# A change to a kernel

A Trainium2 kernel in raw Bass. Each change is traced through the code before it is run; then its result is given, and at the end why.

## The inputs

From the reference program:

~~~python
D_MODEL = 1024
BATCH = 1
SEQ = 512
DEPTH = 2
GRID_W = 64
CTX_LEN = 256
HEAD_DIM = 64
ROPE_THETA = 10000.0
Q_BLOCK = 128
MLA_HEADS = 8
MLA_Q_RANK = 256
MLA_KV_RANK = 128
MLA_NOPE = 64
MLA_ROPE = 32
MLA_V = 64
SWA_HEADS = 8
SWA_KV_HEADS = 2
SWA_GROUP = SWA_HEADS // SWA_KV_HEADS
WINDOW = 128
DIFF_HEADS = D_MODEL // (2 * HEAD_DIM)
D_FF = 2816
ALPHA = (2 * DEPTH) ** 0.25
BETA = (8 * DEPTH) ** -0.25
LN_EPS = 1e-5
RMS_EPS = 1e-6
NEG_INF = -1e30
N_EVEN = (DEPTH + 1) // 2
N_ODD = DEPTH // 2
EVEN_Q_SIZES = (MLA_Q_RANK, SWA_HEADS * HEAD_DIM)
EVEN_KV_SIZES = (MLA_KV_RANK, MLA_ROPE, SWA_KV_HEADS * HEAD_DIM, SWA_KV_HEADS * HEAD_DIM)
EVEN_Q_COLS = sum(EVEN_Q_SIZES)
EVEN_IN = EVEN_Q_COLS + sum(EVEN_KV_SIZES)
EVEN_OUT = MLA_HEADS * MLA_V + SWA_HEADS * HEAD_DIM
DIFF_QK_COLS = DIFF_HEADS * 2 * HEAD_DIM
ODD_IN = 3 * DIFF_QK_COLS
ODD_OUT = DIFF_HEADS * 2 * HEAD_DIM
DEPTH_2 = 1
SSM_WIDTH = D_MODEL // 2
SSM_GROUP = 16
SSM_STATE = 64
DT_MIN = 1e-3
def setup_inputs(seed=0):
    out = dict(first_inputs(seed))
    for name, value in second_inputs(seed + 1).items():
        if name != "x":
            out[name + "_2"] = value
    return out
def setup_inputs(seed=0):
    import zlib
    import numpy as np
    out = dict(_drawn_inputs(seed))
    spreads = {}
    factors = {'b_mod': 7.227,
     'ln1_g': 2.992,
     'ln1_b': 2.835,
     'ln2_g': 3.077,
     'ffn_conv_b': 8.0,
     'mla_q_norm': 8.0,
     'mla_w_qb': 5.814,
     'mla_kv_norm': 8.0,
     'swa_sink': 31.842,
     'diff_lam_q1': 8.0,
     'diff_lam_k1': 5.751,
     'diff_lam_q2': 38.0,
     'diff_lam_k2': 64.0,
     'diff_subln_g': 64.0,
     'mix_norm_g_2': 2.919,
     'ssm_lam_re_2': 200.0,
     'q_norm_g_2': 29.467,
     'k_norm_g_2': 30.691,
     'cmp_pe_2': 12.269,
     'ffn_norm_g_2': 13.573,
     'ln2_b': 4.091,
     'ssm_lam_im_2': 42.776,
     'ssm_b_re_2': 57.928,
     'ssm_b_im_2': 57.464,
     'ssm_c_re_2': 57.408,
     'ssm_c_im_2': 57.296,
     'ssm_log_dt_2': 44.368}
    for name, (base, spread) in spreads.items():
        noise = np.random.default_rng([zlib.crc32(name.encode()), seed]).standard_normal(out[name].shape)
        drawn = base * np.exp(spread * noise) if base else spread * noise
        out[name] = jnp.asarray(drawn.astype(out[name].dtype))
    for name, factor in factors.items():
        out[name] = (out[name] * factor).astype(out[name].dtype)
    return out
~~~

## The kernel

This version passes the check below. Parts that the changes do not touch are left out, as marked.

~~~python
import math
from contextlib import ExitStack
import numpy as np
import concourse.bass as bass
from concourse import mybir
F32 = mybir.dt.float32
F32R = mybir.dt.float32r
I32 = mybir.dt.int32
ALU = mybir.AluOpType
ACT = mybir.ActivationFunctionType
AX_X = mybir.AxisListType.X
P = 128
D = 1024
KD = D // P
S, L = 512, 256
# ... lines 16 to 19 left out
HD = 64
# ... lines 21 to 32 left out
NSA_H = 8
# ... lines 34 to 37 left out
HALF = 12
# ... lines 39 to 58 left out
def mod1_chunks(half, m, down=False):
    if down:
        step = HALF - 1 + m if half == 0 else None
    else:
        step = m - 1 if half == 0 else m - 1 + KD
    steps_ = MF - 1 + KD
    return range(0) if step is None or step < 0 else range(48 * step // steps_, 48 * (step + 1) // steps_)
IN2 = ([("u", m) for m in range(4)] + [("cb", m) for m in range(4)]
       + [(w, m) for m in range(4) for w in ("cc", "cx")]
# ... lines 68 to 75 stand in the diff
CHUNKS = S // STEP
TURNED_AT = {14: (3, 2), 15: (1,), 17: (0,)}
EARLY = 2 * KD
def mod_steps():
    steps, given = [], {0: EARLY, 1: 0}
    def step(where, layer, n):
# ... lines 82 to 84 left out
    for n in range(9):
        step(("even", n), 0, 1)
    for n in range(1, 24):
        step(("swa", n), 0, 1)
    for half, ms in halves():
        for down, tiles_ in ((False, ms), (True, range(KD if half == 0 else 0))):
            for m in tiles_:
                if mod1_chunks(half, m, down):
                    step(("ffn", half, down, m), 1, len(mod1_chunks(half, m, down)))
    step(("ffn", 1, True, 0), 1, 0)
# ... lines 95 to 102 left out
    for key in IN2:
# ... lines 104 to 122 left out
    at, out = 0, {}
# ... lines 124 to 129 left out
def build(nc, io, known):
# ... lines 131 to 136 left out
    with ExitStack() as ctx:
        def sb(name, shape, dt=F32):
            return ctx.enter_context(nc.sbuf_tensor(name, shape, dt))
        X = sb("X", [P, KD, T])
# ... lines 141 to 144 left out
        Y = sb("Y", [P, Y_N])
# ... lines 146 to 158 left out
        PSA = ctx.enter_context(nc.psum_tensor("PSA", [P, PS_RING, 1024], F32))
        PSF = PSA[:].rearrange("p a b -> p (a b)")
        PS = [PSA[:, i, :] for i in range(PS_RING)] + [PSF[:, 3584:4096], PSF[:, 3072:3584],
                                                       PSF[:, 512:1024], PSF[:, 1536:2048],
                                                       PSF[:, 2560:3072]]
        PAIR_T = PSF[:, 2048:3584]
        def const(name, rows=slice(0, P)):
            a, n = C_AT[name]
            return C[rows, a:a + n]
        def par(name, lo=0, n=None, rows=slice(0, P)):
            a, m = P_AT[name]
            return PR[rows, a + lo:a + lo + (m - lo if n is None else n)]
# ... lines 171 to 194 left out
        cmp_weights = sem("cmp_weights")
# ... lines 196 to 204 left out
        head_columns_set = sem("head_columns_set")
        head_squared = sem("head_squared")
        input_ready = sem("input_ready")
        kcmp_normed = sem("kcmp_normed")
# ... lines 209 to 223 left out
        qk_squared = sem("qk_squared")
# ... lines 225 to 237 left out
        psum_filled = [sem(f"psum_filled{i}") for i in range(len(PS))]
        psum_drained = [sem(f"psum_drained{i}") for i in range(len(PS))]
# ... lines 240 to 242 left out
        def one(name, key=None):
            given[name] = given.get(name, 0) + 1
            known[name, key] = given[name]
            return 1
        def value(name, key=None):
            return known.get((name, key), 1)
        def take(key, at=None):
            if at is None:
                given["jobs"] = given.get("jobs", -1) + 1
                at = given["jobs"] % PS_RING
            given["slot", at] = given.get(("slot", at), 0) + 1
            known["job", key] = (at, given["slot", at])
        def slot(key):
            return known.get(("job", key), (0, 1))[0]
        def turn(key):
            return known.get(("job", key), (0, 1))[1]
# ... lines 259 to 262 left out
        def w_last_job(key, *chunk):
            known["chunk", w_index[chunk]] = ("job", key)
# ... lines 265 to 284 left out
        def part(buf, at, *dims):
            n = int(np.prod(dims))
            v = buf[:, at:at + n]
            if len(dims) == 1:
                return v
            names = "abcd"[:len(dims)]
            return v.rearrange(f"p ({' '.join(names)}) -> p {' '.join(names)}",
                               **dict(zip(names, dims)))
# ... lines 293 to 316 left out
        MEANS = {T: part(Y, 16896, P), S: HTMP[:, 0, S:S + P]}
        ROOTS = {T: part(Y, 17024, P), S: HTMP[:, 0, S + P:T]}
        ROOTS2, MIX_SUM = HTMP[:, 1, S:S + P], HTMP[:, 1, S + P:T]
        SQUARES = {"ln1_0": (part(Y, 10240, KD, S), part(Y, 8192, KD, L)),
# ... lines 321 to 325 left out
        for m, at, rest in ((4, 0, 7680), (5, 2048, 8192), (6, 4096, 8704), (7, 10240, 17664)):
# ... lines 327 to 333 left out
        for chunk, buf, at in ((("up", 0, 1), YS, 12288), (("gate", 0, 2), YS, 14336),
                               (("diff_in", 3), YS, 10240), (("diff_in", 4), YS, 12288),
                               (("up", 1, 1), HS, 8192), (("gate", 1, 2), HS, 10240),
                               (("in2", "u", 3), YS, 0), (("in2", "cb", 0), YS, 2048),
                               (("up", 2, 1), YS, 16384), (("gate", 2, 2), YS, 12288)):
# ... lines 339 to 352 left out
        QN = part(Y, 0, 4, S)
# ... lines 354 to 357 left out
        XKV = part(Y, 5120, 2, 16, 32)
# ... lines 359 to 363 left out
        OB = part(Y, 8192, STEP - 1, 2, SSM_T, 32)
        OBJ = [OB[:, j] for j in range(STEP - 1)] + [part(Y, 0, 2, SSM_T, 32)]
# ... lines 366 to 371 stand in the diff
        ETMP = part(C, spare + S, S)
# ... lines 373 to 375 left out
        HK = part(Y, 16128, 2, 32)
        KCS = part(Y, 16192, 64)
        KC = part(Y, 16256, 32)
        GT = part(Y, 16288, 4, 24)
        SSMW = part(Y, 16384, 4, SSM_T, 32)
        BB = SSMW[:, 0:2]
        BP = {3: BB, 2: part(H32, 8192, 2, SSM_T, 32), 1: part(H32, 9216, 2, SSM_T, 32)}
# ... lines 383 to 386 left out
        NP = [part(Y, at, 1024) for at in (8192, 9216, 10240, 14848)]
        NPT = (part(Y, 11264, 1024), part(Y, 13824, 1024))
        PC = part(Y, 12288, 4, 8, 16)
        PCT = part(Y, 12800, S)
        VC = part(Y, 13312, 8, HD)
# ... lines 392 to 526 left out
        def _(pe):
            def mm(out, lhsT, rhs, first, last):
                return pe.matmul(out, lhsT, rhs, start=first, stop=last)
# ... lines 530 to 684 left out
            def column_sums(key, what, r, ks):
                lo, n, _ = norm_ranges(key)[r]
                q = n // 4
                for k in ks:
                    if k == 0:
                        fixed((key, what, r), 5)
                    if what == "mean":
                        tile_ = made_by(key, r, k)
                        pe.wait_ge(psum_drained[slot(tile_)], turn(tile_))
                        src = X[:, k, lo:lo + n]
                    else:
                        pe.wait_ge(squared, value("squared", (key, r, k)))
                        src = SQUARES[key][r][:, k, :]
# ... lines 698 to 709 left out
            def spread(key, what, r):
# ... lines 711 to 713 left out
                if what == "mean":
                    pe.wait_ge(psum_drained[5], turn((key, "mean", r)))
                    src = MEANS[whole(key)]
                elif what == "inverse":
                    pe.wait_ge(inverted, value("inverted", (key, r)))
                    src = ROOTS[whole(key)]
                else:
                    pe.wait_ge(second_inverted, value("second_inverted", (key, r)))
                    src = ROOTS2
# ... lines 723 to 726 left out
            def two_passes(key, run, first, then):
# ... lines 728 to 730 left out
                for m in ms:
                    run(m, 0, None)
                    if m == ms[0]:
                        pe.wait_ge(psum_drained[3], given["slot", 3])
                        if key == "ln2_1":
                            fixed(("mix_constant",), 4)
                            pe.wait_ge(mix_sums, value("mix_sums", "constant"))
                            mm(PS[4][:, 0:1], const("m1024"), eps[:, 2:3], True, True).then_inc(psum_filled[4], 1)
# ... lines 739 to 761 left out
            def rotate(key, src, name="rot64", rows=slice(0, P)):
# ... lines 763 to 766 left out
                mm(ps[rows, 0:S], const(name, rows), src, True, True).then_inc(psum_filled[slot((key, "rot"))], 1)
            def pair_attention(units, score, values):
# ... lines 769 to 782 left out
                def transposes(u, n):
# ... lines 784 to 788 left out
                    for t in range(2):
                        pe.wait_ge(psum_drained[slot((u, "scores", t))], turn((u, "scores", t)))
                        rows = pair_rows(u, n, t)
# ... lines 792 to 795 left out
                def output(u, n):
# ... lines 797 to 810 left out
                    inverse = pair_stat(n)[2]
# ... lines 812 to 1117 left out
            def chunk_inputs(q):
                keys = [("bu", q, h) for h in range(2)]
# ... lines 1120 to 1125 left out
                for ri in range(2):
                    for j in range(STEP):
                        for r in range(4):
                            key, rows = keys[r // 2], slice(32 * r, 32 * r + 32)
# ... lines 1130 to 1134 left out
            def lag_kernels():
# ... lines 1136 to 1140 left out
                for later in range(2):
                    if later:
                        pe.wait_ge(observed, value("observed", 2))
                    for q in range(4):
                        for ri in range(2):
                            for r in range(4):
                                i, rows = 4 * q + r, slice(32 * r, 32 * r + 32)
# ... lines 1148 to 1151 left out
                                else:
                                    ins = mm(half[:, q // 2, :], BB[:, ri, i, :], SSMW[:, 2 + ri, i, :],
                                             ri == 0, ri == 1)
                ins.then_inc(psum_filled[slot(key)], 1)
            def read_out(q):
                key = ("y", q)
                pe.wait_ge(kernels_ready, value("kernels_ready"))
                take(key)
# ... lines 1160 to 1162 left out
                for l in range(STEP):
                    mm(ps[:, :, l:STEP], lag_kernel(l, q), u[:, :, 0:STEP - l], l == 0, False)
                pe.wait_ge(observed, value("observed", 3))
                pe.wait_ge(states_ready, value("states_ready", q))
                for j in range(STEP):
                    for ri in range(2):
                        for r in range(4):
                            ins = mm(ps[32 * r:32 * r + 32, 1:CHUNKS, j], OBJ[j][:, ri, 4 * q + r, :],
                                     XB[q % 2][:, ri, r * CHUNKS:(r + 1) * CHUNKS - 1],
                                     False, j == STEP - 1 and ri == 1)
# ... lines 1173 to 1201 stand in the diff
                    pe.wait_ge(psum_drained[slot(key)], turn(key) - 1)
                pe.wait_ge(head_columns_set, value("head_columns_set"))
                for j in jobs:
                    pe.wait_ge(qk_squared, value("qk_squared", QK_JOBS[j]))
                for q in range(4):
                    for g, j in enumerate(jobs):
                        ins = mm(PS[slot(key)][32 * g:32 * g + 32, 0:P], PICK[:, 30 - 2 * q:62 - 2 * q],
                                 QSQ[:, j % 4, q * P:(q + 1) * P], q == 0, q == 3)
                ins.then_inc(psum_filled[slot(key)], 1)
            def norm_spread(which, jobs, ats):
                pe.wait_ge(head_inverse_ready, value("head_inverse_ready", which))
                for at in ats:
                    key = ("inverse", which, at)
                    take(key, at)
                    if turn(key) > 1:
# ... lines 1217 to 1223 stand in the diff
                            out = PS[at][:, (g % 2) * S + q * P:(g % 2) * S + q * P + P]
                            for h in range(2):
                                c = 32 * g + 2 * q + h
                                ins = mm(out[HD * h:HD * h + HD, :],
                                         const("ident", rows)[:, c:c + 1].broadcast_to((32, HD)),
                                         HEAD_ROOTS[rows, which, :], True, True)
                    ins.then_inc(psum_filled[at], 1)
# ... lines 1231 to 1259 stand in the diff
                pe.wait_ge(cmp_weights, value("cmp_weights"))
                take(key, 5)
# ... lines 1262 to 1264 left out
                for i in range(4):
                    ins = pe.transpose(ps[:, i * P:(i + 1) * P],
                                       PC[:, i, :, :].rearrange("p a b -> p (a b)"), const("ident"))
                ins.then_inc(psum_filled[slot(key)], 1)
            def values_and_gates(between):
# ... lines 1270 to 1279 stand in the diff
                    w = parts(chunk, VG_N)
                    for t in range(4):
                        key = ("vg_out", t // 2)
                        for k in range(3 if c < 2 else 2):
                            x = [HS2[:, a, 3 * c + k, t * P:(t + 1) * P] for a in range(2)]
                            at = (t % 2) * S
                            ins = products(PS[slot(key)][:, at:at + VG_N], x, (w[:, 0, k], w[:, 1, k]),
# ... lines 1287 to 1292 stand in the diff
                    else:
                        w_last_job(("vg_out", 1), *chunk)
# ... lines 1295 to 1304 stand in the diff
                if n % 4 == 3 and n < 12:
                    chunk_inputs(n // 4 + 1)
                if n == 3:
# ... lines 1308 to 1323 stand in the diff
            def nsa_scores(u, n):
                _, p, i, b = u
                key = (u, "scores")
                if n < 2:
                    keys = ("inverse", 1, 0)
                    pe.wait_ge(psum_drained[slot(keys)], turn(keys))
                take(key, n % 2)
                if turn(key) > 1:
                    pe.wait_ge(psum_drained[slot(key)], turn(key) - 1)
                for t in range(2):
                    r = slice(HD * t, HD * t + HD)
                    ins = mm(PS[slot(key)][:, t * S:t * S + nsa_width(u)], QN[r, p, i * P:(i + 1) * P],
                             (KSL, KWN)[b][r, 0:nsa_width(u)], True, True)
                ins.then_inc(psum_filled[slot(key)], 1)
            def nsa_turn(u, n):
                key, i = (u, "turned"), u[2]
                take(key, 2)
# ... lines 1341 to 1343 left out
                for t in range(2):
                    for c in range(i + 1):
                        at = (t * (i + 1) + c) * P
                        ins = pe.transpose(PS[slot(key)][:, at:at + P],
                                           NP[n % 4][:, t * S + c * P:t * S + c * P + P], const("ident"))
                ins.then_inc(psum_filled[slot(key)], 1)
            def nsa_output(u, n):
                _, p, i, b = u
                key = ("nsa_out", p)
                if i == b == 0:
                    take(key, 4 + p % 2)
                    if turn(key) > 1:
                        pe.wait_ge(psum_drained[slot(key)], turn(key) - 1)
                outs = [PS[slot(key)][HD * t:HD * t + HD, i * P:(i + 1) * P] for t in range(2)]
                if b == 0:
                    for t in range(2):
                        mm(outs[t], VC[:, 2 * p + t, :], PCT[:, i * P:(i + 1) * P], True, False)
                pe.wait_ge(psum_drained[slot((u, "turned"))], turn((u, "turned")))
                for c in range(i + 1):
                    for t in range(2):
                        at = (t * (i + 1) + c) * P
                        ins = mm(outs[t], (VSL, VWN)[b][:, c, t * HD:(t + 1) * HD],
                                 NPT[n % 2][:, at:at + P], False, b == 1 and c == i)
                if i == 3 and b:
                    ins.then_inc(psum_filled[slot(key)], 1)
# ... lines 1369 to 1375 stand in the diff
                if n == 4:
                    pe.wait_ge(psum_drained[slot(("cmp_turned",))], turn(("cmp_turned",)))
# ... lines 1378 to 1401 left out
        def _(act):
            def link(ins):
                n = steps["act_step"] = steps["act_step"] + 1
                ins.then_inc(act_step, 1)
                act.wait_ge(act_step, n)
            def copy_out(key, dst, rows=slice(0, P), lo=0, n=T, scale=1.0, func=ACT.Copy):
                act.wait_ge(psum_filled[slot(key)], turn(key))
                ps = PS[slot(key)]
                act.activation(dst, ps[rows, lo:lo + n], func, scale=scale).then_inc(psum_drained[slot(key)], 1)
            def root(key, dst, n, which, scale=1.0, rows=slice(0, P)):
                act.wait_ge(psum_filled[slot(key)], turn(key))
                ps = PS[slot(key)]
                act.activation(dst, ps[rows, 0:n], ACT.Sqrt, bias=eps[rows, which:which + 1],
                               scale=scale).then_inc(psum_drained[slot(key)], 1)
# ... lines 1416 to 1430 left out
            def round_input(key, k, src, dst):
                act.wait_ge(input_made, value("input_made", (key, k)))
                act.activation(dst, src, ACT.Copy).then_inc(input_rounded, one("input_rounded", (key, k)))
            def norm_of(key):
# ... lines 1435 to 1463 left out
                def spread_inverse(r):
                    act.wait_ge(psum_drained[5 if r else 4], turn((key, "spread", "inverse", r)))
# ... lines 1466 to 1566 left out
            def feed_forward(f, n):
                for half, ms in halves():
# ... lines 1569 to 1572 left out
                    for m in ms:
# ... lines 1574 to 1578 left out
                        if f < 2:
                            act.activation(gc, ps[:, 0:n], ACT.Identity,
                                           scale=par("conv_w", f * 66 + 22 + m, 1),
                                           bias=par("conv_b", f * 22 + m, 1)).then_inc(gate_begun, one("gate_begun", (f, m)))
# ... lines 1583 to 1727 left out
            def in2(key):
# ... lines 1729 to 1737 left out
                elif what == "q2":
                    if m == 0:
                        act.wait_ge(psum_filled[slot(("y", 3))], turn(("y", 3)))
                    copy_out(key, QN[:, m, :], n=S)
                elif what in ("ksel", "kwin"):
                    copy_out(key, {"ksel": KSL, "kwin": KWN}[what], n=S)
                more_weights(("in2",) + key)
            def keep_kernels():
# ... lines 1746 to 1748 left out
                for r in range(4):
                    rows = slice(32 * r, 32 * r + 32)
                    ins = act.activation(later[rows, :, :, 32 * r:32 * r + 32], ps[rows], ACT.Copy)
                ins.then_inc(psum_drained[slot(("lags",))], 1)
            def values_and_gates():
                for j in range(2):
                    key = ("vg_out", j)
                    act.wait_ge(psum_filled[slot(key)], turn(key))
                    ps = PS[slot(key)][:].rearrange("p (t c) -> p t c", t=2)
                    act.activation(VSL[:, 2 * j:2 * j + 2, :], ps[:, :, 0:P], ACT.Copy)
# ... lines 1759 to 1777 stand in the diff
                act.activation(QSQ[:, j % 4, :], QN[:, m, :] if what == "q2" else {"ksel": KSL, "kwin": KWN}[what],
                               ACT.Square).then_inc(qk_squared, one("qk_squared", QK_JOBS[j]))
            def keep_compressed():
                act.wait_ge(psum_filled[slot(("kcmp",))], turn(("kcmp",)))
                ps = PS[slot(("kcmp",))]
                act.activation(KCS[:, 0:32], ps[:, 0:32], ACT.Square).then_inc(kcmp_squared, one("kcmp_squared"))
                copy_out(("kcmp",), KC, n=32)
            for key in IN2[:4]:
# ... lines 1786 to 1796 stand in the diff
                if 16 <= n < 19:
                    square_of(n - 15)
                if n == 3:
                    keep_kernels()
# ... lines 1801 to 1817 stand in the diff
                    key, w = (u, "turned"), nsa_width(u)
# ... lines 1819 to 1856 left out
        def _(pool):
            def link(ins):
                n = steps["pool_step"] = steps["pool_step"] + 1
                ins.then_inc(pool_step, 1)
                pool.wait_ge(pool_step, n)
# ... lines 1862 to 1882 left out
            pool.tensor_copy(KM[64:96, :, :], KR[64:96, :].unsqueeze(1).broadcast_to((32, MLA_H, T))).then_inc(shared_key_spread, one("shared_key_spread"))
# ... lines 1884 to 1906 left out
        def _(dve):
            def link(ins):
                n = steps["dve_step"] = steps["dve_step"] + 1
                ins.then_inc(dve_step, 1)
                dve.wait_ge(dve_step, n)
            tt, ts, stt = dve.tensor_tensor, dve.tensor_scalar, dve.scalar_tensor_tensor
            def early_sums(q):
                key = ("early", q, "sums")
                dve.wait_ge(psum_filled[slot(key)], turn(key))
                tt(MOD[:, 0, 0:16, :].rearrange("p (h c) s -> p h c s", h=2)[:, :, 2 * q:2 * q + 2, :],
                   PS[slot(key)][:, 0:8].rearrange("p (h c s) -> p h c s", h=2, c=2),
                   par("b_mod", 0, 16).rearrange("p (h c) -> p h c", h=2)[:, :, 2 * q:2 * q + 2].unsqueeze(3)
                   .broadcast_to((P, 2, 2, 2)), ALU.add).then_inc(psum_drained[slot(key)], 1)
# ... lines 1920 to 1965 left out
            def rope(key, dst, rows=slice(0, P), tab="64", tmp=None):
# ... lines 1967 to 1971 left out
                tt(tmp[rows], ps[rows, 0:S], sin, ALU.mult).then_inc(psum_drained[slot((key, "rot"))], 1)
                link(tt(dst, dst, cos, ALU.mult))
                tt(dst, dst, tmp[rows], ALU.add).then_inc(rope_done, one("rope_done", key))
# ... lines 1975 to 2002 left out
            def norm_of(key, gate, after=None):
# ... lines 2004 to 2037 left out
                def inverse(r):
                    q = ranges[r][1] // 4
                    root = ROOTS[n_all][:, 0:q]
                    dve.wait_ge(psum_drained[5], turn((key, "var", r)))
                    dve.reciprocal(root, root).then_inc(inverted, one("inverted", (key, r)))
# ... lines 2043 to 2048 left out
                    stt(total, PS[8][:, q:2 * q], 2.0, total, ALU.mult, ALU.add).then_inc(psum_drained[8], 1)
                    dve.wait_ge(psum_drained[8], turn((key, "mix", r)))
                    tt(total, total, root, ALU.mult).then_inc(mix_sums, one("mix_sums", r))
# ... lines 2052 to 2054 left out
                def norm(r, k):
                    lo, n, _ = ranges[r]
                    x, ps = X[:, k, lo:lo + n], PS[spread_at(r)][:, 0:n]
                    if k == 0:
                        dve.wait_ge(psum_filled[spread_at(r)], turn((key, "spread", "inverse", r)))
# ... lines 2060 to 2145 left out
            def pair_attention(units, first_tile):
# ... lines 2147 to 2157 left out
                for n in range(len(units) + 3):
# ... lines 2159 to 2184 left out
                    if 1 <= n <= len(units):
# ... lines 2186 to 2188 left out
                        _, sums, inverse = pair_stat(n - 1)
                        dve.reciprocal(inverse, sums).then_inc(sums_inverted, one("sums_inverted", u))
# ... lines 2191 to 2274 left out
            def next_inputs(j):
                src, dst = BP[j + 1], BP[j]
# ... lines 2277 to 2358 left out
            dve.tensor_reduce(stat[:, 32:34], Y[:, 18432:18560].rearrange("p (a c) -> p a c", a=2),
                                     AX_X, ALU.add).then_inc(lambda_logs, one("lambda_logs"))
# ... lines 2361 to 2373 left out
            for n in range(11):
# ... lines 2375 to 2392 left out
                if n == 9:
                    dve.wait_ge(psum_drained[slot(("kva_ms",))], turn(("kva_ms",)))
                    link(dve.reciprocal(RST[:, 1, :], RST[:, 1, :]))
                    stt(KVA, KVA, par("kv_norm"), RST[:, 1, :], ALU.mult, ALU.mult).then_inc(low_rank_normed, one("low_rank_normed", 1))
# ... lines 2397 to 2426 left out
            for n in range(len(units) + 6):
# ... lines 2428 to 2445 left out
                if 1 <= n <= len(units):
# ... lines 2447 to 2449 left out
                    _, s0, s1, inverse, ratio = diff_stat(n - 1)
# ... lines 2451 to 2453 left out
                    stt(p0, p1, ratio, p0, ALU.mult, ALU.add).then_inc(rows_normalised, one("rows_normalised", u))
# ... lines 2455 to 2476 left out
            dve.tensor_reduce(eps[:, 2:3], LN_SCALE[:, :, 1], AX_X, ALU.add)                .then_inc(mix_sums, one("mix_sums", "constant"))
            feed_forward(1, LAT)
            norm_of("ln2_1", lambda m, s: MOD[:, 1, 40 + m, s:s + 1])
            def in2(key):
# ... lines 2481 to 2486 left out
                elif what in ("kc", "vc"):
                    which = {"kc": 0, "vc": 1}[what]
                    dve.wait_ge(psum_filled[slot(key)], turn(key))
                    ps = PS[slot(key)]
                    for half in range(2):
                        rows = slice(64 * half, 64 * half + 64)
                        pe_ = par("pe", 16 * which, 16, rows).unsqueeze(2).broadcast_to((64, 16, 16))
                        for g in range(2):
                            of = slice(64 * g, 64 * g + 64)
                            src = ps[of, 0:S].rearrange("p (b j s) -> p j b s", b=16, s=2)[:, :, :, half]
# ... lines 2497 to 2569 left out
            def spread_values():
                dve.wait_ge(psum_filled[slot(("vcmp",))], turn(("vcmp",)))
                ps = PS[slot(("vcmp",))]
                tt(VC, ps[:, 0:HD].unsqueeze(1).broadcast_to((P, NSA_H, HD)),
                   const("head_rows").unsqueeze(2).broadcast_to((P, NSA_H, HD)), ALU.mult)\
                    .then_inc(psum_drained[slot(("vcmp",))], 1)
            def norm_heads(j):
                what, m = QK_JOBS[j]
                buf, gain = {"q2": (QN[:, m, :], stat[:, 38:39]), "ksel": (KSL, par("kn", 1, 1)),
                             "kwin": (KWN, par("kn", 2, 1))}[what]
                key = ("inverse", j // 4, j % 4 // 2)
                dve.wait_ge(psum_filled[slot(key)], turn(key))
                ins = stt(buf, buf, gain, PS[slot(key)][:, (j % 2) * S:(j % 2 + 1) * S], ALU.mult, ALU.mult)
                if j % 2:
                    ins.then_inc(psum_drained[slot(key)], 1)
            def invert_roots(which):
                key, roots = ((("q_ms",), HEAD_ROOTS[:, 0, :]), (("k_ms",), HEAD_ROOTS[0:64, 1, :]))[which]
                dve.wait_ge(psum_drained[slot(key)], turn(key))
                dve.reciprocal(roots, roots).then_inc(head_inverse_ready, one("head_inverse_ready", which))
            link(ts(stat[:, 38:39], par("qn"), HD ** -0.5, None, ALU.mult))
            def add_skip():
                dve.wait_ge(psum_drained[slot(("lags",))], turn(("lags",)))
                for q in range(4):
                    ins = stt(lag_kernel(0, q), const("ident"), par("ssm_d", q, 1), lag_kernel(0, q),
                              ALU.mult, ALU.add)
                ins.then_inc(kernels_ready, one("kernels_ready"))
            for n, key in enumerate(IN2_TILES):
                if n % 4 == 0 and n < 16:
                    chunk_states(n // 4)
                if n < STEP:
# ... lines 2600 to 2645 stand in the diff
                if n < len(NSA_UNITS):
                    u = NSA_UNITS[n]
                    key, w = (u, "scores"), nsa_width(u)
                    dve.wait_ge(psum_filled[slot(key)], turn(key))
                    both = PS[slot(key)].rearrange("p (t c) -> p t c", t=2)
                    diagonal = both[:, :, w - P:w]
# ... lines 2652 to 2657 stand in the diff
                    w = nsa_width(u)
                    _, sums, inverse = nsa_stat(n - 2)
                    dve.wait_ge(psum_drained[slot((u, "scores"))], turn((u, "scores")))
                    gates = GT[:, i, 6 * p:6 * p + 6].rearrange("p (t b) -> p t b", b=3)[:, :, 1 + b]
                    link(dve.reciprocal(inverse, sums))
                    link(tt(inverse, inverse, gates, ALU.mult))
                    for t in range(2):
                        rows = NP[(n - 2) % 4][:, t * S:t * S + w]
                        ins = ts(rows, rows, inverse[:, t:t + 1], None, ALU.mult)
# ... lines 2667 to 2673 left out
            for n, (src, dst) in enumerate(((U, US), (CX, CXS))):
# ... lines 2675 to 2723 left out
    def cols(w, at, n=P):
# ... lines 2725 to 2791 left out
    for n, key in enumerate(plan):
# ... lines 2793 to 2795 left out
def pack_params(i):
    def states(v):
        return v.reshape(SSM_T, P).T
    def rows(v, n=1):
        return np.broadcast_to(v.reshape(1, -1), (P, v.size))
    cols = {
# ... lines 2802 to 2816 left out
        "kn": np.tile(i["k_norm_g_2"][0].T, (2, 1)),
# ... lines 2818 to 2886 left out
~~~

## The check

Each version is built for the chip and then run in the instruction-level simulator with its race detector on. The run must end, and the outputs must be finite and agree with the reference within bounds. A version can fail by a data race, a semaphore race, a deadlock, NaN or inf, wrong values, a read of memory that it has not written, or a refusal by the build. The simulator fills memory that was never written with NaN and refuses most reads of bytes that still belong to an earlier tile.

## Change 1, to the kernel above

~~~diff
--- before.py
+++ after.py
@@ -68,8 +68,8 @@
        + [("kc", 0), ("vc", 0)] + [("q2", m) for m in (2, 3, 0, 1)] + [("ksel", 0), ("kwin", 0)]
        + [("vg", c) for c in range(3)])
 IN2_TILES = IN2[4:24]
-HIDDEN_STEP = 14
-CMP_AT = [(IN2_TILES[HIDDEN_STEP + n // 2], ("cmp1", n // 4, n % 4)) for n in range(8)] + [(("ksel", 0), ("cmp2",))]
+HIDDEN_AFTER = (13, 14, 14, 15, 15, 16, 16, 17)
+CMP_AT = [(IN2_TILES[n], ("cmp1", c // 4, c % 4)) for c, n in enumerate(HIDDEN_AFTER)] + [(("kwin", 0), ("cmp2",))]
 QK_JOBS = IN2[18:24]
 HEAD_OF = [p + 4 * t for p in range(4) for t in range(2)]
 STEP = 4
@@ -366,6 +366,9 @@
         QSQ = part(Y, 8192, 4, S)
         HEAD_ROOTS = part(Y, 10240, 2, P)
         PICK = part(Y, 20480, 64)
+        FOLD = part(Y, 20544, 32)
+        KCD = part(Y, 20576, 32)
+        HSUM = part(Y, 14848, 2, 2 * P)
         ZT = part(Y, 4096, 2, S)
         spare = C_AT["cos64"][0]
         SM = part(C, spare, 32, SSM_T)
@@ -1173,29 +1176,36 @@
                 ins.then_inc(psum_filled[slot(key)], 1)
             HIDDEN_AT = ((4, 6), (7, 8))
             def hidden(which, part_):
-                keys = [("hidden", which, m) for m in range(2)]
+                key = ("hidden_parts", which)
                 if part_ == 0:
-                    key = (("kc", "vc")[which], 0)
-                    pe.wait_ge(psum_drained[slot(key)], turn(key))
+                    source = (("kc", "vc")[which], 0)
+                    pe.wait_ge(psum_drained[slot(source)], turn(source))
                     for h in range(2):
                         pe.wait_ge(psum_drained[slot(("bu", 3, h))], turn(("bu", 3, h)))
-                    for key, at in zip(keys, HIDDEN_AT[which]):
-                        take(key, at)
-                        if turn(key) > 1:
-                            pe.wait_ge(psum_drained[slot(key)], turn(key) - 1)
+                    take(key, (4, 7)[which])
+                    if turn(key) > 1:
+                        pe.wait_ge(psum_drained[slot(key)], turn(key) - 1)
                 chunk = ("cmp1", which, part_)
                 pe.wait_ge(weights_landed[w_slot(*chunk)], w_turn(*chunk))
                 w = W[:, w_slot(*chunk), :].rearrange("p (j c) -> p j c", c=256)
-                for m, key in enumerate(keys):
-                    for j in range(4):
-                        ins = mm(PS[slot(key)][:, 0:32], w[:, j, m * P:(m + 1) * P], XKV[:, which, 4 * part_ + j, :],
-                                 part_ == j == 0, part_ == j == 3)
-                    if part_ == 3:
-                        ins.then_inc(psum_filled[slot(key)], 1)
+                for j in range(4):
+                    ins = mm(PS[slot(key)][32 * j:32 * j + 32, 0:256], XKV[:, which, 4 * part_ + j, :], w[:, j, :],
+                             part_ == 0, part_ == 3)
                 if part_ < 3:
                     ins.then_inc(weights_used, last_use(*chunk))
                 else:
-                    w_last_job(keys[1], *chunk)
+                    ins.then_inc(psum_filled[slot(key)], 1)
+                    w_last_job(key, *chunk)
+            def hidden_sums(which):
+                key, parts_key = ("hidden", which), ("hidden_parts", which)
+                pe.wait_ge(head_columns_set, value("head_columns_set"))
+                pe.wait_ge(psum_drained[slot(parts_key)], turn(parts_key))
+                take(key, (6, 8)[which])
+                if turn(key) > 1:
+                    pe.wait_ge(psum_drained[slot(key)], turn(key) - 1)
+                for m in range(2):
+                    ins = mm(PS[slot(key)][:, 32 * m:32 * m + 32], HSUM[:, which, m * P:(m + 1) * P], FOLD, True, True)
+                ins.then_inc(psum_filled[slot(key)], 1)
             def norm_sums(key, jobs, at):
                 take(key, at)
                 if turn(key) > 1:
@@ -1217,7 +1227,7 @@
                         pe.wait_ge(psum_drained[at], turn(key) - 1)
                 for a, at in enumerate(ats):
                     if a:
-                        pe.wait_ge(psum_drained[slot(("k_ms",))], turn(("k_ms",)))
+                        pe.wait_ge(psum_drained[slot(("kcmp_ms",))], turn(("kcmp_ms",)))
                     for q in range(4):
                         for g in (2 * a, 2 * a + 1):
                             rows = slice(32 * g, 32 * g + 32)
@@ -1231,29 +1241,30 @@
             def compressed_keys():
                 pe.wait_ge(weights_landed[w_slot("cmp2")], w_turn("cmp2"))
                 wk = W[:, w_slot("cmp2"), 0:256].rearrange("p (k c) -> p k c", k=2)
-                for m in range(2):
-                    pe.wait_ge(psum_drained[slot(("hidden", 0, m))], turn(("hidden", 0, m)))
+                pe.wait_ge(psum_drained[slot(("hidden", 0))], turn(("hidden", 0)))
                 project(("kcmp",), lambda k: wk[:, k, :], 2, lambda k, lo, n: HK[:, k, :], ((0, 32, 0),), at=7)
             def compressed_values():
                 wv = W[:, w_slot("cmp2"), 256:384].rearrange("p (k c) -> p k c", k=2)
-                for m in range(2):
-                    pe.wait_ge(psum_drained[slot(("hidden", 1, m))], turn(("hidden", 1, m)))
+                pe.wait_ge(psum_drained[slot(("hidden", 1))], turn(("hidden", 1)))
                 project(("vcmp",), lambda k: HID[:, k, :], 2, lambda k, lo, n: wv[:, k, :], ((0, HD, 0),), at=8)
                 w_last_job(("vcmp",), "cmp2")
-            def compressed_scores():
+            def compressed_dots():
                 pe.wait_ge(kcmp_normed, value("kcmp_normed"))
-                key = ("cmp_scores",)
+                key = ("cmp_dots",)
                 take(key, 1)
                 if turn(key) > 1:
                     pe.wait_ge(psum_drained[slot(key)], turn(key) - 1)
-                ps = PS[slot(key)]
-                for h in range(NSA_H):
-                    g = h % 2
-                    r = slice(HD * g, HD * g + HD)
-                    for i in range(4):
-                        at = g * S + (i * 4 + h // 2) * 16
-                        ins = mm(ps[:, at:at + 16],
-                                 QN[r, h // 2, i * P:(i + 1) * P], KC[r, g * 16:(g + 1) * 16], True, True)
+                for p in range(4):
+                    ins = mm(PS[slot(key)][32 * p:32 * p + 32, 0:S], KCD, QN[:, p, :], True, True)
+                ins.then_inc(psum_filled[slot(key)], 1)
+            def compressed_scores():
+                dots, key = ("cmp_dots",), ("cmp_scores",)
+                pe.wait_ge(psum_drained[slot(dots)], turn(dots))
+                take(key, 7)
+                if turn(key) > 1:
+                    pe.wait_ge(psum_drained[slot(key)], turn(key) - 1)
+                for i in range(4):
+                    ins = pe.transpose(PS[slot(key)][:, i * P:(i + 1) * P], PCT[:, i * P:(i + 1) * P], const("ident"))
                 ins.then_inc(psum_filled[slot(key)], 1)
             def compressed_turned():
                 key = ("cmp_turned",)
@@ -1270,10 +1281,6 @@
                 for j in range(2):
                     take(("vg_out", j), 2 + j)
                     pe.wait_ge(psum_drained[slot(("vg_out", j))], turn(("vg_out", j)) - 1)
-                for which in range(2):
-                    for m in range(2):
-                        key = ("hidden", which, m)
-                        pe.wait_ge(psum_drained[slot(key)], turn(key))
                 for c in range(3):
                     chunk = ("in2", "vg", c)
                     pe.wait_ge(weights_split, s_index[chunk] + 1)
@@ -1287,6 +1294,8 @@
                                            c + k == 0, c == 2 and k == 1)
                         if c == 2 and t % 2:
                             ins.then_inc(psum_filled[slot(key)], 1)
+                        if c == 1 and t == 1:
+                            compressed_scores()
                     if c < 2:
                         ins.then_inc(weights_used, last_use(*chunk))
                         between(c)
@@ -1295,10 +1304,9 @@
             def between_values(c):
                 if c == 0:
                     norm_sums(("k_ms",), (4, 5), 7)
-                    norm_spread(0, range(4), (0, 1))
+                    compressed_dots()
                 else:
                     norm_spread(1, (4, 5), (0,))
-                    compressed_scores()
             chunk_inputs(0)
             for n, key in enumerate(IN2_TILES):
                 tile(key, ("in2",) + key, HS2, LAT)
@@ -1308,16 +1316,19 @@
                     lag_kernels()
                 if n % 4 == 0 and 4 <= n <= 16:
                     read_out(n // 4 - 1)
-                if HIDDEN_STEP <= n < HIDDEN_STEP + 4:
-                    for step in (2 * (n - HIDDEN_STEP), 2 * (n - HIDDEN_STEP) + 1):
-                        hidden(step // 4, step % 4)
-                if n == 19:
+                for c, after in enumerate(HIDDEN_AFTER):
+                    if after == n:
+                        hidden(c // 4, c % 4)
+                if n == 17:
+                    hidden_sums(0)
+                if n == 18:
+                    hidden_sums(1)
+                    compressed_keys()
                     norm_sums(("q_ms",), range(4), 6)
-                if n == 18:
-                    compressed_keys()
-                    compressed_values()
+            compressed_values()
             pe.wait_ge(kcmp_squared, value("kcmp_squared"))
             project(("kcmp_ms",), lambda k: const("m64"), 1, lambda k, lo, n: KCS[:, 0:32], ((0, 32, 0),), at=7)
+            norm_spread(0, range(4), (0, 1))
             given["jobs"] = 4 * (given["jobs"] // 4) + 3
             pe.wait_ge(psum_drained[slot(("vcmp",))], turn(("vcmp",)))
             values_and_gates(between_values)
@@ -1369,7 +1380,7 @@
             for n in range(len(NSA_UNITS) + 4):
                 if n < len(NSA_UNITS):
                     nsa_scores(NSA_UNITS[n], n)
-                if n == 1:
+                if n == 2:
                     for key in (("vg_out", 0), ("vg_out", 1)):
                         pe.wait_ge(psum_drained[slot(key)], turn(key))
                     compressed_turned()
@@ -1759,19 +1770,20 @@
                     act.activation(VWN[:, 2 * j:2 * j + 2, :], ps[:, :, P:2 * P], ACT.Copy)
                     act.activation(GT[:, 2 * j:2 * j + 2, :], ps[:, :, 2 * P:VG_N], ACT.Sigmoid)\
                         .then_inc(psum_drained[slot(key)], 1)
+            def keep_parts(which):
+                copy_out(("hidden_parts", which), HSUM[:, which, :], n=2 * P)
             def hidden_keys():
+                copy_out(("hidden", 0), HK.rearrange("p m c -> p (m c)"), n=64, func=ACT.Gelu_apprx_tanh)
+            def hidden_values():
+                key = ("hidden", 1)
+                act.wait_ge(psum_filled[slot(key)], turn(key))
                 for m in range(2):
-                    copy_out(("hidden", 0, m), HK[:, m, :], n=32, func=ACT.Gelu_apprx_tanh)
-            def hidden_values():
-                for m in range(2):
-                    key = ("hidden", 1, m)
-                    act.wait_ge(psum_filled[slot(key)], turn(key))
-                    src = PS[slot(key)][:, 0:32].rearrange("p (g c) -> p g c", g=2)
+                    src = PS[slot(key)][:, 32 * m:32 * m + 32].rearrange("p (g c) -> p g c", g=2)
                     dst = HID[:, m, :].rearrange("p (h g c) -> p h g c", g=2, c=16)
                     for g in range(2):
                         ins = act.activation(dst[:, :, g, :], src[:, g, :].unsqueeze(1).broadcast_to((P, 4, 16)),
                                              ACT.Gelu_apprx_tanh)
-                    ins.then_inc(psum_drained[slot(key)], 1)
+                ins.then_inc(psum_drained[slot(key)], 1)
             def square_of(j):
                 what, m = QK_JOBS[j]
                 act.wait_ge(psum_drained[slot((what, m))], turn((what, m)))
@@ -1786,11 +1798,14 @@
                 in2(key)
             for n, key in enumerate(IN2_TILES):
                 if n == 16:
+                    keep_parts(0)
+                if n == 18:
                     hidden_keys()
-                if n == 18:
+                    keep_parts(1)
+                if n == 19:
                     hidden_values()
-                if n == 19:
                     keep_compressed()
+                    root(("q_ms",), HEAD_ROOTS[:, 0, :], P, 1)
                 in2(key)
                 if n == 16:
                     square_of(0)
@@ -1801,17 +1816,17 @@
                 if n % 4 == 0 and 4 <= n <= 16:
                     q = n // 4 - 1
                     copy_out(("y", q), U[:, q, :], n=S, func=ACT.Gelu_apprx_tanh)
-            root(("q_ms",), HEAD_ROOTS[:, 0, :], P, 1)
+            root(("kcmp_ms",), KCS[:, 32:64], 32, 1)
             square_of(4)
             square_of(5)
-            root(("kcmp_ms",), KCS[:, 32:64], 32, 1)
             root(("k_ms",), HEAD_ROOTS[0:64, 1, :], P, 1, rows=slice(0, 64))
+            copy_out(("cmp_dots",), PCT, n=S)
             act.wait_ge(cmp_shifted, value("cmp_shifted"))
             flat = PC[:].rearrange("p a b c -> p (a b c)")
             act.activation(flat, flat, ACT.Exp).then_inc(cmp_exped, one("cmp_exped"))
             values_and_gates()
             for n in range(len(NSA_UNITS) + 5):
-                if n == 2:
+                if n == 3:
                     copy_out(("cmp_turned",), PCT, n=S)
                 if 3 <= n < len(NSA_UNITS) + 3:
                     u = NSA_UNITS[n - 3]
@@ -2600,46 +2615,55 @@
                     observe(n)
                 if n in (6, 10):
                     chunk_phasors(n // 4 + 1)
-                if n == 19:
-                    spread_values()
                 if n == 16:
+                    dve.memset(KCD, 0.0)
                     link(dve.memset(PICK, 0.0))
                     dve.memset(PICK[0:HD, 30:31], 1.0 / HD)
-                    dve.memset(PICK[HD:P, 31:32], 1.0 / HD).then_inc(head_columns_set, one("head_columns_set"))
+                    dve.memset(PICK[HD:P, 31:32], 1.0 / HD)
+                    dve.tensor_reduce(FOLD, const("ident").rearrange("p (g c) -> p c g", g=4), AX_X, ALU.add)\
+                        .then_inc(head_columns_set, one("head_columns_set"))
+                if n == 19:
+                    invert_roots(0)
                 in2(key)
                 if n == 3:
                     add_skip()
-            invert_roots(0)
+            spread_values()
             dve.wait_ge(psum_drained[slot(("kcmp_ms",))], turn(("kcmp_ms",)))
             link(dve.reciprocal(KCS[:, 32:64], KCS[:, 32:64]))
-            stt(KC, KC, par("kn", 0, 1), KCS[:, 32:64], ALU.mult, ALU.mult).then_inc(kcmp_normed, one("kcmp_normed"))
+            for g in range(2):
+                rows, cols_ = slice(HD * g, HD * g + HD), slice(16 * g, 16 * g + 16)
+                ins = stt(KCD[rows, cols_], KC[rows, cols_], par("kn", 0, 1, rows), KCS[rows, 32 + 16 * g:48 + 16 * g],
+                          ALU.mult, ALU.mult)
+            ins.then_inc(kcmp_normed, one("kcmp_normed"))
+            for j in range(4):
+                norm_heads(j)
             invert_roots(1)
-            for j in range(6):
-                norm_heads(j)
             dve.wait_ge(psum_filled[slot(("cmp_scores",))], turn(("cmp_scores",)))
             ps = PS[slot(("cmp_scores",))]
             mask = const("cmp_mask").rearrange("p (a c) -> p a c", a=4)
-            for odd in range(2):
-                ins = tt(PC[:, :, odd::2, :],
-                         ps[:, odd * S:odd * S + 256].rearrange("p (i h c) -> p i h c", i=4, c=16),
-                         mask.unsqueeze(2).broadcast_to((P, 4, 4, 16)), ALU.add)
-            ins.then_inc(psum_drained[slot(("cmp_scores",))], 1)
+            tt(PC, ps[:, 0:S].rearrange("p (i h c) -> p i h c", i=4, c=16),
+               mask.unsqueeze(2).broadcast_to((P, 4, NSA_H, 16)), ALU.add)\
+                .then_inc(psum_drained[slot(("cmp_scores",))], 1)
             dve.wait_ge(psum_drained[slot(("cmp_scores",))], turn(("cmp_scores",)))
             rows_ = PC[:].rearrange("p a b c -> p (a b) c")
             mx = stat[:, 64:96]
             link(dve.tensor_reduce(mx, rows_, AX_X, ALU.max))
             link(ts(mx, mx, NEG / 10, None, ALU.max))
             tt(rows_, rows_, mx.unsqueeze(2).broadcast_to((P, 32, 16)), ALU.subtract).then_inc(cmp_shifted, one("cmp_shifted"))
+            for j in (4, 5):
+                norm_heads(j)
             dve.wait_ge(cmp_exped, value("cmp_exped"))
             link(dve.tensor_reduce(mx, rows_, AX_X, ALU.add))
             link(ts(mx, mx, 1e-30, None, ALU.max))
             link(dve.reciprocal(mx, mx))
-            for j in range(2):
-                dve.wait_ge(psum_drained[slot(("vg_out", j))], turn(("vg_out", j)))
-            g0 = GT[:].rearrange("p i (h b) -> p i h b", b=3)[:, :, :, 0]
-            m4 = mx.rearrange("p (i h) -> p i h", i=4)
-            link(tt(m4, m4, g0, ALU.mult))
-            tt(rows_, rows_, mx.unsqueeze(2).broadcast_to((P, 32, 16)), ALU.mult).then_inc(cmp_weights, one("cmp_weights"))
+            def gate_compressed():
+                for j in range(2):
+                    dve.wait_ge(psum_drained[slot(("vg_out", j))], turn(("vg_out", j)))
+                g0 = GT[:].rearrange("p i (h b) -> p i h b", b=3)[:, :, :, 0]
+                m4 = mx.rearrange("p (i h) -> p i h", i=4)
+                link(tt(m4, m4, g0, ALU.mult))
+                tt(rows_, rows_, mx.unsqueeze(2).broadcast_to((P, 32, 16)), ALU.mult)\
+                    .then_inc(cmp_weights, one("cmp_weights"))
             for n in range(len(NSA_UNITS) + 6):
                 if n in (6, 8, 10):
                     more_weights(("in2", "vg", (n - 6) // 2))
@@ -2652,6 +2676,8 @@
                     link(tt(diagonal, diagonal, const("after").unsqueeze(1).broadcast_to((P, 2, P)), ALU.add))
                     dve.tensor_reduce(nsa_stat(n)[0], both[:, :, 0:w], AX_X, ALU.max, negate=True)\
                         .then_inc(row_max, one("row_max", u))
+                if n == 1:
+                    gate_compressed()
                 if 2 <= n < len(NSA_UNITS) + 2:
                     u = NSA_UNITS[n - 2]
                     _, p, i, b = u
~~~

### Trace

1. Diff by hunk.
 - `HIDDEN_AFTER`/`CMP_AT`: cmp1 chunks move to tiles 13 to 17, and cmp2 is listed at kwin.
 - New Y ranges: `FOLD` 20544..20575, `KCD` 20576..20607, `HSUM` 14848..15359.
 - `hidden` writes `hidden_parts` to PS[4] and PS[7]. The new `hidden_sums` writes PS[6] and PS[8].
 - `norm_spread` waits on `kcmp_ms` instead of `k_ms`.
 - The compressed keys, values, dots and scores use PS[7], PS[8], PS[1] and PS[7].
 - `values_and_gates` loses the hidden waits and calls `compressed_scores` at c = 1, t = 1.
 - `between_values` loses `norm_spread(0, ...)`, which moves in front of `values_and_gates`.
 - PE, ACT and DVE loops are reordered. `gate_compressed` and `compressed_turned` move to n = 1 and n = 2.

2. Bank map. PSA is [P, 4, 1024], since PS[4] to PS[8] slice 4096 columns. PS[1] is columns 1024:2048, banks 2 and 3. `PSF[:, 1536:2048]` is PS[7], the second half of PS[1], bank 3. PS[6] is bank 1, inside PS[0]. PS[8] is bank 5, inside PS[2]. PS[5] and PS[4] are banks 6 and 7, inside PS[3]. Each alias has its own pair of semaphores, so a wait on `psum_drained[7]` is not by itself a wait on `psum_drained[1]`.

3. Do the four partial products keep their accumulation bits? Each j writes its own quadrant, `[32 * j:32 * j + 32, 0:256]`, starting at `part_ == 0` and continuing through part 3. The Trainium skill's PSUM page says clearing is per bank and quadrant, so the four starts do not erase each other. Operands are [128, 32] and [128, 256], giving [32, 256]: legal.

4. Is the folding right? `FOLD[p, c]` sums `ident[p, 32g + c]` over g, so it is 1 where p % 32 = c. HSUM[:, which, 128 columns] against FOLD gives [128, 32], the sum over j. FOLD precedes `head_columns_set`, for which `hidden_sums` waits. The two m products start separately in one bank on disjoint columns, and neither accumulates afterwards, so the cleared bits do no harm.

5. Slots around tiles 13 to 19. hidden(0, 0) after tile 13 waits for kc and both bu 3 drains. kc is tile 12, and `chunk_states(3)` runs at DVE n = 12. ACT at n = 16 empties PS[4]. PE at n = 17 waits for that and fills PS[6]. ACT at n = 18 takes PS[6], then PS[7]. PE at n = 18 waits for that and fills PS[8], then kcmp in PS[7] and q_ms in PS[6], each after the previous turn's drain. No cycle appears in these waits. cmp2 is consumed before kwin although listed at kwin; the loader's lines are left out, so nothing is concluded from this. The other users of Y 14848 around n = 16 and the value of Y_N are also left out.

6. Early q work. squares 0 to 3 end at ACT n = 18, so `norm_sums(("q_ms",), range(4), 6)` can finish. ACT n = 19 runs `root`, and DVE n = 19 inverts after `psum_drained` of q_ms. PE then runs `compressed_values`, kcmp_ms in PS[7], and `norm_spread(0, range(4), (0, 1))`. For at = 0, the q_ms data in bank 1 is already drained. For at = 1, `pe.wait_ge(psum_drained[slot(("kcmp_ms",))], ...)` protects bank 3 before PS[1] is written. This direction closes.

7. Is the reverse direction protected? After `norm_spread(0)`, PS[1] holds the spread inverses for jobs 2 and 3. Job 3 has g = 3, so it lies at `(g % 2) * S` = 512 onwards: bank 3, that is PS[7]. DVE reads it in `norm_heads(3)` as `PS[slot(key)][:, (j % 2) * S:(j % 2 + 1) * S]`, columns 512:1024 of PS[1], and increments `psum_drained[1]` there.
 The next PE writer of bank 3 is `norm_sums(("k_ms",), (4, 5), 7)` in `between_values(0)`. Its matmuls write `PS[slot(key)][32 * g:32 * g + 32, 0:P]` for g = 0 and 1: partitions 0 to 63, columns 0 to 127 of PS[7]. Those are columns 512 to 639 of PS[1], the q = 0 block of job 3.

8. Which waits lie between? Inside `norm_sums` they are `psum_drained[7]` at turn − 1, `head_columns_set`, and `qk_squared` for jobs 4 and 5. The turn − 1 job on slot 7 is kcmp_ms, drained by ACT's `root(("kcmp_ms",), ...)`. `head_columns_set` comes from DVE at n = 16. The squares come from ACT's `square_of(4)` and `square_of(5)`, directly after that root, and wait only for the ksel and kwin drains. None follows `norm_heads(3)`.
 Before them PE waits for vcmp's drain, which DVE gives in `spread_values()`, ahead of the kcmp reciprocal and all four norms. The `vg_out` slots wait for earlier turns of PS[2] and PS[3]. `weights_split` for chunk 0 remains; its producer is left out, but the printed DVE lines from `spread_values()` to `norm_heads(3)` contain no split.

9. Does a later wait cover it? `compressed_dots` takes slot 1, and its turn − 1 wait is exactly on the drain of inverse(0, 1). In `between_values(0)`, however, it stands after `norm_sums`. Before the change k_ms was produced first, and the spread waited for its drain at `if a:`; that order was the protection. The moved spread now comes first and the new wait names kcmp_ms, so nothing printed replaces it.

10. Consequence. PE's k_ms write and DVE's read of job 3's inverses share bank 3 in quadrants 0 and 1 with no ordering. The twelve product groups of chunk c = 0 may give DVE time to finish, but elapsed time is not an order. If the write comes first, QN of job 3 is multiplied by mean squares or their partial sums. If they coincide, the Trainium skill's PSUM page names a bank collision, because semaphores must guard by bank and quadrant.

11. Remaining places. The dots' slot 1 wait also covers the norms of jobs 0 to 3. KCD is zeroed at DVE n = 16 ahead of a linked memset and its diagonal blocks are written before `kcmp_normed`. Score columns `(i h c)` with h = 2p + g match the rows 32p + 16g + c of PCT. Scores in PS[7] follow k_ms's drain, and the first two NSA scores wait for inverse(1, 0), which DVE drains after reading the compressed scores. `gate_compressed` at DVE n = 1 precedes PE's `compressed_turned` at n = 2, whose result ACT copies at n = 3 before PE's wait at n = 4. These close.

12. Weighing. The unordered pair of step 8 exists on every schedule, whether or not values are damaged. No earlier deadlock or illegal operand is found in the printed lines. The forecast is a data race on bank 3 between the k_ms matmuls and `norm_heads(3)`.

Verdict before the run: it fails with a data race (chance of passing: 8 in 100).

### Result

The version failed with a data race.

~~~text
PsumBankConflict: PSUM bank conflict (core 0): PE WRITE(PSA) and the earlier DVE READ(PSA) both use PSUM bank 3, partitions 0-31, and nothing orders them: the earlier instruction is DVE instruction #1919 and engine PE is only synchronized with DVE instructions through #1912.
Prior Instruction I-25021 : DVE TensorScalarPtr wait:S[psum_filled1]>=171 out=[dt.float32@Y_set+512:[[20736, 128], [1, 512]]] in=[dt.float32@Y_set+512:[[20736, 128], [1, 512]], dt.float32@stat_set+38:[[128, 128], [1, 1]], dt.float32@PSA_set+1536:[[4096, 128], [1, 512]]] op0=AluOpType.mult reverse0=False op1=AluOpType.mult reverse1=False apply_transpose=False is_tensor_scalar_addr=False is_scalar_tensor_tensor=True is_tensor_tensor_scan=False negate_second_output=False  update:S[psum_drained1]++1
Current Instruction I-14164 :  PE Matmult wait:S[qk_squared]>=6 out=[dt.float32@PSA_set+1536:[[4096, 32], [1, 128]]] in=[dt.float32@Y_set+8192:[[20736, 128], [1, 128]], dt.float32@Y_set+20510:[[20736, 128], [1, 32]]] start_tensor_calc=True stop_tensor_calc=False tile_size=(128, 32) tile_position=(0, 0) 
~~~

## Trying a fix

Steps 7 to 9 already found this fault. Output `Y_set+512` with `PSA_set+1536` is `norm_heads(3)`; the PE matmul, waiting for `qk_squared` 6, is k_ms at g = q = 0. PE's order stops at DVE #1912, short of #1919. The repair must wait for `("inverse", 0, 1)`.

~~~diff
--- before.py
+++ after.py
@@ -1304,4 +1304,6 @@
             def between_values(c):
                 if c == 0:
+                    spread_key = ("inverse", 0, 1)
+                    pe.wait_ge(psum_drained[slot(spread_key)], turn(spread_key))
                     norm_sums(("k_ms",), (4, 5), 7)
                     compressed_dots()
~~~

The added wait orders k_ms after the last read of bank 3 by `norm_heads(3)`. That norm needs only work PE has already issued, and `invert_roots(1)` comes after it, so no cycle appears. The next increment of slot 1 follows `compressed_dots`, so the count stays safe. The other printed bank aliases are ordered. The left-out `nsa_stat` columns, which `gate_compressed` now follows, and the left-out loader remain the main risk of a hidden second fault. Chance of passing: 83 in 100.

The patched version passed the check.

The run confirms that the wait on the drain of `("inverse", 0, 1)` orders k_ms after `norm_heads(3)` without a deadlock; the patched version was not run on a chip. It cures the fault and keeps the change. The k_ms products now start only after the norms of jobs 0 to 3; with the spread first and these slots, the read by `norm_heads(3)`, the last of the four, requires that. Calling `compressed_dots()` before `norm_sums` would bring the same slot 1 wait forward, but that was not tried.

## Why change 1 failed

The rule is in the message and on the PSUM page of the Trainium skill: guard by bank and quadrant. Slot 7 and slot 1 share bank 3 under separate semaphores, and the drain for which k_ms waits on slot 7, that of kcmp_ms, comes before `norm_heads(3)`: DVE itself waits for it ahead of the norms. Before the change k_ms came first, and the spread waited for its drain at `if a:`. A run on hardware could give wrong values, by a collision or by overwritten inverses; none was made.

The trace in hindsight. The forecast was right. Steps 7 to 9 decided it, and they hold.

Steps 5 and 8 left the loader, other users of Y 14848 and the producer of `weights_split` open. The failing run settles that `weights_split` does not order this pair. The patched version shows that the loader order and `HSUM` pass the check. No second fault was named.

To carry over. When a reorder moves a PSUM producer across a job whose slot overlaps the same bank under another semaphore, check that some wait still orders the write after the last access of another engine to that bank and quadrant. The overlapping slot's drain serves, and so does any later event that is itself ordered after that access; the slot's own drain serves only if it too is ordered after that access.
